# A change to a kernel

A Trainium2 kernel in raw Bass. Each change is traced through the code before it is run; then its result is given, and at the end why.

## The inputs

From the reference program:

~~~python
D_MODEL = 1024
BATCH = 1
SEQ = 256
DEPTH = 2
CHUNK = 64
N_MIXERS = 2
POOL_WINDOWS = (2, 4, 8, 16)
N_POOL_GROUPS = len(POOL_WINDOWS)
POOL_GROUP_DIM = D_MODEL // N_POOL_GROUPS
HEAD_DIM = 64
N_HEADS = D_MODEL // HEAD_DIM
Q_BLOCK = 128
D_FF_DENSE = ((8 * D_MODEL // 3 + 127) // 128) * 128
N_EXPERTS = 8
TOP_K = 2
D_FF_EXPERT = 7 * D_MODEL // 2
RMS_EPS = 1e-6
N_POOL_LAYERS = (DEPTH + 1) // 2
N_ATTN_LAYERS = DEPTH // 2
N_DENSE_LAYERS = (DEPTH + 1) // 2
N_MOE_LAYERS = DEPTH // 2
NEG_INF = -1e30
kernel_name = "hybrid_pool_fox_moe_trunk"
_drawn_inputs = setup_inputs
def setup_inputs(seed: int = 0) -> dict:
    key = jax.random.key(seed)
    ks = jax.random.split(key, 16)
    D, H = D_MODEL, N_HEADS
    def nrm(k, shape, fan_in):
        return jax.random.normal(k, shape, jnp.float32) * (fan_in ** -0.5)
    x = jax.random.normal(ks[0], (BATCH, SEQ, D), jnp.float32)
    norm_g = 1.0 + 0.05 * jax.random.normal(ks[1], (DEPTH, 4, D), jnp.float32)
    pool_w = nrm(ks[2], (N_POOL_LAYERS, N_POOL_GROUPS, POOL_GROUP_DIM, POOL_GROUP_DIM), POOL_GROUP_DIM)
    pool_scale = 1.0 + 0.1 * jax.random.normal(ks[3], (N_POOL_LAYERS, D), jnp.float32)
    attn_w_in = nrm(ks[4], (N_ATTN_LAYERS, D, 3 * D + H), D)
    attn_b_f = 3.0 + 0.5 * jax.random.normal(ks[5], (N_ATTN_LAYERS, H), jnp.float32)
    attn_w_out = nrm(ks[6], (N_ATTN_LAYERS, D, D), D)
    ffn_w_gate = nrm(ks[7], (N_DENSE_LAYERS, D, D_FF_DENSE), D)
    ffn_w_up = nrm(ks[8], (N_DENSE_LAYERS, D, D_FF_DENSE), D)
    ffn_w_down = nrm(ks[9], (N_DENSE_LAYERS, D_FF_DENSE, D), D_FF_DENSE)
    moe_w_router = nrm(ks[10], (N_MOE_LAYERS, D, N_EXPERTS), D)
    moe_w_gate = nrm(ks[11], (N_MOE_LAYERS, N_EXPERTS, D, D_FF_EXPERT), D)
    moe_w_up = nrm(ks[12], (N_MOE_LAYERS, N_EXPERTS, D, D_FF_EXPERT), D)
    moe_w_down = nrm(ks[13], (N_MOE_LAYERS, N_EXPERTS, D_FF_EXPERT, D), D_FF_EXPERT)
    return {"x": x, "norm_g": norm_g, "pool_w": pool_w, "pool_scale": pool_scale,
            "attn_w_in": attn_w_in, "attn_b_f": attn_b_f, "attn_w_out": attn_w_out,
            "ffn_w_gate": ffn_w_gate, "ffn_w_up": ffn_w_up, "ffn_w_down": ffn_w_down,
            "moe_w_router": moe_w_router, "moe_w_gate": moe_w_gate,
            "moe_w_up": moe_w_up, "moe_w_down": moe_w_down}
def setup_inputs(seed=0):
    import zlib
    import numpy as np
    out = dict(_drawn_inputs(seed))
    spreads = {}
    factors = {}
    for name, (base, spread) in spreads.items():
        noise = np.random.default_rng([zlib.crc32(name.encode()), seed]).standard_normal(out[name].shape)
        drawn = base * np.exp(spread * noise) if base else spread * noise
        out[name] = __import__('jax').numpy.asarray(drawn.astype(out[name].dtype))
    for name, factor in factors.items():
        out[name] = (out[name] * factor).astype(out[name].dtype)
    return out
~~~

## The kernel

This version passes the check below. Parts that the changes do not touch are left out, as marked.

~~~python
from contextlib import ExitStack
import numpy as np
import concourse.bass as bass
from concourse import mybir
P = 128
D = 1024
KB = D // P
T = 256
TB = T // P
HALF = 512
POOL_WINDOWS = (2, 4, 8, 16)
POOL_G = len(POOL_WINDOWS)
H = 16
HD = D // H
LO_ROW = 64
F_DENSE = 2816
FG = 256
N_FG = F_DENSE // FG
E = 8
# ... lines 20 to 24 left out
RAW_SLOTS = 10
# ... lines 26 to 29 left out
QK_U0 = V_U0 + 4
OUT_U0 = QK_U0 + H // 2
MOE_U0 = OUT_U0 + 4
# ... lines 33 to 43 left out
C_IDENT = 0
C_ONES = 128
C_TRIS = 256
C_MASK = 384
# ... lines 48 to 54 stand in the diff
    n = 1
    for tb in range(TB):
        for i, to in enumerate((sel, sel2)):
            ops.tensor_scalar(to[:, tb, :], iota, gpos[:, tb, i:i + 1], None, ALU.is_equal).then_inc(chain, 1)
            n += 1
    eng.wait_ge(chain, before + n)
    for tb in range(TB):
        ops.tensor_tensor(gsel[:, tb, :], sel[:, tb, :], gate[:, tb, 0:1].to_broadcast([P, P]),
                          ALU.mult).then_inc(chain, 1)
        n += 1
    eng.wait_ge(chain, before + n)
    ops.tensor_tensor(sel[:, :, :], sel[:, :, :], sel2[:, :, :], ALU.add).then_inc(ready, 1)
    eng.wait_ge(ready, ready_count)
    for tb in range(TB):
# ... lines 69 to 76 left out
def trunk(nc, x_d, norm_g, pool_w, pool_scale, w_in, b_f, w_out, ffn_gate, ffn_up, ffn_down,
# ... lines 78 to 85 left out
    with ExitStack() as ctx:
        def sb(name, shape, dt=f32):
            return ctx.enter_context(nc.sbuf_tensor(name, shape, dt))
        def sem(name):
            return ctx.enter_context(nc.semaphore(name))
# ... lines 91 to 95 left out
        xn = sb("xn", [P, TB, D])
        h_hi = sb("h_hi", [P, KB, T], f32r)
        h_lo = sb("h_lo", [P, KB, T], f32r)
# ... lines 99 to 106 left out
        consts = sb("consts", [P, C_ALL])
        sums = sb("sums", [P, 8, TB, 2])
        root_t = sb("root_t", [P, 5, TB])
        rstd = sb("rstd", [P, 8, TB])
        silu = sb("silu", [P, HALF])
# ... lines 112 to 116 left out
        ctab = sb("ctab", [P, 12, E])
        ahead = sb("ahead", [P, E, E])
        prod = sb("prod", [P, TB, 2, E])
# ... lines 120 to 125 stand in the diff
        with ExitStack() as attn:
            def sa(name, shape, dt=f32):
                return attn.enter_context(nc.sbuf_tensor(name, shape, dt))
            qk = sa("qk", [P, 2 * T])
            logit = sa("logit", [P, 2, 3 * P])
            pT = sa("pT", [P, 2, 3 * P])
            fz = sa("fz", [H, T])
# ... lines 133 to 137 left out
            nmx = sa("nmx", [P, H // 2, 4])
            den = sa("den", [P, H // 2, 4])
            rden = sa("rden", [P, H // 2, 4])
# ... lines 141 to 146 stand in the diff
        gselT = sb("gselT", [P, T])
        sel2 = sb("sel2", [P, TB, P])
        lg = sb("lg", [P, TB, E])
# ... lines 150 to 172 left out
        bank = [ctx.enter_context(nc.psum_tensor(f"bank{i}", [P, HALF], f32)) for i in range(8)]
        ident = consts[:, C_IDENT:C_IDENT + P]
# ... lines 175 to 178 left out
        unit_used = sem("unit_used")
# ... lines 180 to 188 left out
        gain_in = [sem("gain_in0"), sem("gain_in1")]
        out_in = sem("out_in")
# ... lines 191 to 196 stand in the diff
        y0_psum = sem("y0_psum")
        y_done = sem("y_done")
        scale_in = sem("scale_in")
        yg_done = sem("yg_done")
        x_done = sem("x_done")
        silu_done = sem("silu_done")
        act_done = sem("act_done")
        aT_psum = sem("aT_psum")
# ... lines 205 to 213 left out
        v_done = sem("v_done")
        q_done = sem("q_done")
        k_done = sem("k_done")
        s_psum = sem("s_psum")
# ... lines 218 to 255 left out
        def moe_landed(p, j):
            s, places = moe_slot(j), [moe_slot(i) for i in range(ROUND_UNITS)]
            here = 16 * places.count(s)
            before = on_slot[s] if s < RAW_SLOTS else 0
# ... lines 260 to 268 left out
        def u_gate(g):
            return FFN_U0 + (0 if g == 0 else 3 * g - 1 + 0)
        def u_up(g):
            return u_gate(g) + 1
# ... lines 273 to 292 left out
        def sq_at(n, tb):
            if n == 0:
                return tb + 1
# ... lines 296 to 304 stand in the diff
            return slot.rearrange("p (b n) -> p b n", n=n)
        def part(t, s, n):
            return blocks_of(t[:, s, :], n)
        def input_part(t, phase, b):
            if phase == 0:
                return t[:, 2 * b:2 * b + 2, :]
            return t[:, 4 * (b % 2):4 * (b % 2) + 4, (b // 2) * P:(b // 2 + 1) * P]
        def input_bank(phase, b):
            return (3, 7, 1, 2)[b] if phase == 3 and b < 4 else b
        def bank_blocks(phase, b):
            return bank[input_bank(phase, b)][:, :].rearrange("p (b n) -> p b n", n=T if phase == 0 else P)
        block = ctx.enter_context(nc.Block())
        @block.sync
        def _(sp):
            def rows(w, first, blocks, col, n):
                return w[first * P:(first + blocks) * P, col:col + n].rearrange("(b p) n -> p b n", p=P)
            def load(u, src, n):
                if u >= RAW_SLOTS:
                    sp.wait_ge(unit_used, u - RAW_SLOTS + 1)
                sp.dma_start(part(raw, u % RAW_SLOTS, n), src).then_inc(raw_in[u % RAW_SLOTS], 16)
            for tb in range(TB):
                sp.dma_start(x[:, tb, :], x_d[0, tb * P:(tb + 1) * P, :]).then_inc(x_in[tb], 16)
            sp.dma_start(gain[:, 0, :], norm_g[0, 0:1, :].to_broadcast([P, D])).then_inc(gain_first[0], 16)
            sp.dma_start(bands[:, :, :], bands_d).then_inc(bands_in, 16)
# ... lines 329 to 336 stand in the diff
            sp.dma_start(small_w[:, :, H:H + E],
                         w_router[0].rearrange("(k p) n -> p k n", p=P)).then_inc(small_in, 16)
            sp.dma_start(bf[:, :], b_f.rearrange("o h -> h o")).then_inc(small_in, 16)
# ... lines 340 to 388 left out
            def expert_b(p, e):
                gate_e, up_e, down_e = matrix(moe_gate, e), matrix(moe_up, e), matrix(moe_down, e)
                for s in range(-1, N_BG):
                    if s < N_BG - 1:
                        n, blocks = b_cols(s + 1), KB // units_b(s + 1)
# ... lines 394 to 409 left out
            for tb in range(TB):
                for half in range(2):
                    cols = slice(half * HALF, (half + 1) * HALF)
# ... lines 413 to 416 left out
        def _(sc):
# ... lines 418 to 422 left out
            def hi(u):
                split_hi(u % SPLIT_SLOTS, slot_of(u), landed[u],
                         u - SPLIT_SLOTS + 1 if u >= SPLIT_SLOTS else None)
# ... lines 426 to 430 left out
            def post_squares(n, tb, source, ready, squared, after=None):
                sc.wait_ge(*ready)
                for half in range(2):
                    if half == 1 and after is not None:
                        sc.wait_ge(yg_done, after)
                    nc.scalar.activation(squared(tb, half), source(tb, half), ACT.Square,
                                         accum_out=sums[:, n, tb, half:half + 1]).then_inc(sq_done, 1)
            def in_xn(tb, half):
                return xn[:, tb, half * HALF:(half + 1) * HALF]
            def in_v(tb, half):
# ... lines 441 to 443 left out
            def in_y(tb, half):
                return y[:, tb, half * HALF:(half + 1) * HALF]
# ... lines 446 to 466 stand in the diff
            def silu_group(q, used):
                sc.wait_ge(unit_used, used)
# ... lines 469 to 485 stand in the diff
                    hi(u_down(g) + 1)
                else:
                    hi(V_U0)
                    sc.wait_ge(unit_used, u_down(g - 1) + 1)
                    aT_high(g + 1, g + 1)
                    hi(V_U0 + 1)
            def ffn_out(tb, half):
# ... lines 493 to 502 stand in the diff
            sc.wait_ge(fz_done, 1)
# ... lines 504 to 514 stand in the diff
                for i in range(2):
                    sc.wait_ge(pT_psum, 2 * j + i + 1)
                    if j > 0:
                        sc.wait_ge(o_psum, j)
                    nc.scalar.activation(pT[:, i, :], bank[4 + i][:, 0:3 * P], ACT.Copy).then_inc(pT_done, 1)
            def out_hi(j):
                sc.wait_ge(o_psum, j + 1)
# ... lines 522 to 531 stand in the diff
                for i in range(2):
                    for b in range(TB):
                        sc.wait_ge(mx_done, 2 * j + i + 1)
                        nc.scalar.activation(logit[:, i, b * P:(2 * b + 1) * P], logit[:, i, b * P:(2 * b + 1) * P],
                                             ACT.Exp, bias=nmx[:, j, 2 * i + b:2 * i + b + 1],
                                             accum_out=den[:, j, 2 * i + b:2 * i + b + 1]).then_inc(exp_done, 1)
            hi(OUT_U0 + 2)
# ... lines 539 to 553 stand in the diff
            nc.scalar.activation(gtmp[:, :, 1:2], gtmp[:, :, 0:1], ACT.Exp).then_inc(gexp_done, 1)
            nc.scalar.activation(silu[:, 0:1], consts[:, C_ONES:C_ONES + 1], ACT.Silu)
            def he_hi(p, ahead=0):
                for i in range(2):
                    sc.wait_ge(he_psum, p * 3 + (3 * ahead + i + 1))
                    nc.scalar.activation(h_hi[:, 4 * i:4 * i + 4, 0:P], bank_blocks(3, 6 + i),
                                         ACT.Copy).then_inc(he_hi_done, 1)
            he_hi(0)
            hi(MOE_U0 + 3)
            sc.wait_ge(pairs_done, 1)
            pairs = sc.value_load(rtab_i[0:1, 0:1], min_val=PAIRS, max_val=PAIRS + X_PAIRS)
            with sc.Fori(0, pairs) as p:
# ... lines 566 to 569 left out
                def used(j):
# ... lines 571 to 617 left out
        def _(ve):
            steps = [0]
            def link(ins):
                steps[0] += 1
                ins.then_inc(dve, 1)
                ve.wait_ge(dve, steps[0])
# ... lines 624 to 627 left out
            def lo(u):
                split_lo(u % SPLIT_SLOTS, slot_of(u), u + 1)
            def root(n, first, blocks=1):
                m, m4, r, t, p = (root_t[:, i, first:first + blocks] for i in range(5))
                total = sums[:, n, first:first + blocks, 0]
                ve.wait_ge(sq_done, sq_at(n, first + blocks - 1))
                if n % 2:
                    link(nc.vector.tensor_tensor(total, total, sums[:, n, first:first + blocks, 1], ALU.add))
                nc.vector.tensor_scalar(m4, total, 0.25 / D, 0.25 * EPS, ALU.mult, ALU.add)
                link(nc.vector.tensor_scalar(m, total, 1.0 / D, EPS, ALU.mult, ALU.add))
                link(nc.vector.tensor_scalar(r.bitcast(i32), m.bitcast(i32), -0.5, float(0x5F3759DF),
                                             ALU.mult, ALU.add))
                for scaled, op in ((m, "newton"), (m4, None)):
                    if blocks == 1:
                        link(nc.vector.scalar_tensor_tensor(t, r, scaled, r, ALU.mult, ALU.mult))
                    else:
                        link(nc.vector.tensor_tensor(t, r, r, ALU.mult))
                        link(nc.vector.tensor_tensor(t, t, scaled, ALU.mult))
                    if op:
# ... lines 647 to 657 stand in the diff
                gain_landed(n)
                nc.vector.scalar_tensor_tensor(xn[:, tb, :], x[:, tb, :], rstd[:, n, tb:tb + 1],
                                               gain[:, n % 2, :], ALU.mult, ALU.mult).then_inc(xn_done, 1)
            def add_normed(n, tb, scaled):
                nc.vector.scalar_tensor_tensor(x[:, tb, :], scaled[:, tb, :], rstd[:, n, tb:tb + 1], x[:, tb, :],
                                               ALU.mult, ALU.add).then_inc(x_done, 1)
            def scale_bank(n, tb, to, source, ready, beside):
# ... lines 665 to 669 left out
                for half in (1, 0):
                    cols = slice(half * HALF, (half + 1) * HALF)
                    if beside and half == 0:
                        ve.wait_ge(sq_done, sq_at(n, tb) - 1)
                    nc.vector.tensor_tensor(to[:, tb, cols], source(tb, half), gain[:, n % 2, cols],
                                            ALU.mult).then_inc(yg_done, 1)
                yg[0] += 2
            def scaled_ready():
                ve.wait_ge(yg_done, yg[0])
            yg = [0]
# ... lines 680 to 688 stand in the diff
            root(0, 1)
# ... lines 690 to 695 stand in the diff
                    cols = slice(half * HALF, (half + 1) * HALF)
                    nc.vector.tensor_tensor(y[:, tb, cols], bank[4 + 2 * tb + half][:, :], scale[:, cols],
                                            ALU.mult).then_inc(y_done, 1)
            def pooled_gain(tb):
                ve.wait_ge(y_done, 2 * tb + 2)
                nc.vector.tensor_tensor(xn[:, tb, :], y[:, tb, :], gain[:, 1, :], ALU.mult).then_inc(yg_done, 1)
# ... lines 702 to 705 left out
            pooled_gain(0)
            root(1, 0)
# ... lines 708 to 725 stand in the diff
                                        ALU.subtract).then_inc(small_lo, 1)
            def gated(q, used):
                ve.wait_ge(silu_done, q)
# ... lines 729 to 747 stand in the diff
                    lo(V_U0 + 1)
            def ffn_out(tb, half):
                return bank[4 + 2 * tb + half][:, :]
            scale_bank(3, 0, y, ffn_out, (y0_psum, 2), True)
            root(3, 0)
# ... lines 753 to 772 stand in the diff
            ve.wait_ge(fl_done, 1)
            link(nc.vector.tensor_tensor(fz[:, :], fz[:, :], fl[:, :], ALU.add))
            nc.vector.tensor_tensor_scan(ncT[:, :], fz[:, :], fz[:, :], 0.0, ALU.add, ALU.bypass).then_inc(dve, 1)
# ... lines 776 to 780 left out
            nc.vector.tensor_tensor(ncT2[LO_ROW:LO_ROW + H, :], ncT[:, :], ncT2[0:H, :].bitcast(f32),
                                    ALU.subtract).then_inc(ncT_done, 1)
            lo(QK_U0 + 1)
            def out_lo(j):
                ve.wait_ge(o_hi_done, j + 1)
# ... lines 786 to 795 stand in the diff
                    if j > 0:
                        ve.wait_ge(pT_psum, 2 * (j - 1) + i + 1)
# ... lines 798 to 803 left out
                    nc.vector.tensor_scalar(nmx[:, j, 2 * i:2 * i + 2], mx[:, j, 2 * i:2 * i + 2], -1.0, None,
                                            ALU.mult).then_inc(mx_done, 1)
                if j > 0:
                    out_lo(j - 1)
                for i in range(2):
                    ve.wait_ge(exp_done, 4 * j + 2 * i + 2)
                    link(nc.vector.reciprocal(rden[:, j, 2 * i:2 * i + 2], den[:, j, 2 * i:2 * i + 2]))
                    for b in range(TB):
                        lt = logit[:, i, b * P:(2 * b + 1) * P]
                        step = nc.vector.tensor_scalar(lt, lt, rden[:, j, 2 * i + b:2 * i + b + 1], None, ALU.mult)
                    step.then_inc(p_done, 1)
# ... lines 815 to 820 stand in the diff
            iota8 = consts[:, C_IOTA:C_IOTA + E]
            tie, key, place, small, base, cap, big, incl, more, shift, first = (ctab[:, i, :] for i in range(11))
            nc.vector.tensor_scalar(tie, iota8, -1.0, float(E), ALU.mult, ALU.add)
# ... lines 824 to 828 left out
            for i, slots in enumerate((CAP_B, CAP)):
                nc.vector.memset(slots_step[:, i, :, :], float(slots))
            scale_bank(5, 0, v, attn_out, (y0_psum, 3), True)
# ... lines 832 to 852 stand in the diff
            for tb in range(TB):
                step = nc.vector.max_index(topi[:, tb, :], top[:, tb, :], lg[:, tb, :])
            link(step)
            link(nc.vector.tensor_copy(topf[:, :, :], topi[:, :, 0:2]))
            nc.vector.tensor_tensor(gtmp[:, :, 0:1], top[:, :, 1:2], top[:, :, 0:1], ALU.subtract).then_inc(gap_done, 1)
# ... lines 858 to 861 left out
            nc.vector.tensor_tensor(mboth[:, :, :], m12[:, :, 0, :], m12[:, :, 1, :], ALU.add).then_inc(m_done, 1)
            ve.wait_ge(m_done, 1)
            link(nc.vector.tensor_scalar(away[:, :, :], mboth[:, :, 0:1], float(-2 * T), float(2 * T),
                                         ALU.mult, ALU.add))
            ve.wait_ge(gexp_done, 1)
# ... lines 867 to 872 stand in the diff
            link(nc.vector.tensor_tensor(pos0[:, :, :], rank_ps[:, :, 0:1], away[:, :, :], ALU.add))
# ... lines 874 to 877 left out
            def he_lo(p, ahead=0, halves=range(2)):
                for i in halves:
                    ve.wait_ge(he_hi_done, p * 2 + (2 * ahead + i + 1))
                    nc.vector.tensor_tensor(h_lo[:, 4 * i:4 * i + 4, 0:P], bank_blocks(3, 6 + i),
                                            h_hi[:, 4 * i:4 * i + 4, 0:P].bitcast(f32),
                                            ALU.subtract).then_inc(he_lo_done, 1)
# ... lines 884 to 928 left out
            with ve.Fori(0, pairs) as p:
                def lo_e(j):
                    split_lo((MOE_U0 + j) % SPLIT_SLOTS, moe_slot(j), p * ROUND_UNITS + (MOE_U0 + j + 1))
                def used(j):
                    return p * ROUND_UNITS + (MOE_U0 + j + 1)
                def accumulate(scattered):
                    for tb in range(TB):
                        for half in range(2):
                            cols = slice(half * HALF, (half + 1) * HALF)
# ... lines 938 to 990 left out
            for tb in range(TB):
                for half in range(2):
                    cols = slice(half * HALF, (half + 1) * HALF)
                    nc.vector.scalar_tensor_tensor(x[:, tb, cols], xn[:, tb, cols], rstd[:, 7, tb:tb + 1],
                                                   x[:, tb, cols], ALU.mult, ALU.add).then_inc(x_done, 1)
        @block.tensor
        def _(pe):
            mm = nc.tensor.matmul
# ... lines 999 to 1002 left out
            def keep_warm(n, source=ident, to=bank[0]):
                for _ in range(n):
                    mm(to[:, 0:P], source, source, start=True, stop=True)
            def weights(u, n):
                s = u % SPLIT_SLOTS
# ... lines 1008 to 1018 stand in the diff
                for k in range(KB):
                    step = three(to, wide[:, k, 0:n], wide[:, k, n:2 * n], h_hi[:, k, :], h_lo[:, k, :],
                                 k == 0, k == KB - 1)
# ... lines 1022 to 1025 left out
            pe.wait_ge(xn_done, 1)
# ... lines 1027 to 1039 left out
            hi, lo = weights(0, FG)
            for tb in range(TB):
                tok = slice(tb * P, (tb + 1) * P)
                for g in range(POOL_G):
                    if tb == 0:
                        pe.wait_ge(h_lo_done, g + 1)
                    to = bank[4 + 2 * tb + g // 2][:, (g % 2) * FG:(g % 2 + 1) * FG]
                    for i in range(2):
                        k = 2 * g + i
                        step = three(to, h_hi[:, k, tok], h_lo[:, k, tok], hi[:, k, :], lo[:, k, :], i == 0, i == 1)
# ... lines 1050 to 1060 stand in the diff
                    step.then_inc(unit_used, 1)
            def transpose_act(q, sources):
                pe.wait_ge(act_done, q)
                pe.wait_ge(aT_lo_done, q - 1) if not isinstance(q, int) or q > 1 else None
                for i, source in enumerate(sources):
                    step = nc.tensor.transpose(bank[2][:, i * P:(i + 1) * P], source, ident)
# ... lines 1067 to 1074 stand in the diff
                if g < N_FG - 1:
                    pe.wait_ge(silu_done, g + 1)
                    ffn_in(u_gate(g + 1), bank[0])
# ... lines 1078 to 1081 left out
                hi, lo = weights(u_down(g), D)
                for tb in range(TB):
                    for half in range(2):
                        cols = slice(half * HALF, (half + 1) * HALF)
# ... lines 1086 to 1091 left out
                step.then_inc(unit_used, 1)
            def v_unit(i, blocks=range(TB)):
                hi, lo = weights(V_U0 + i, HALF)
                for tb in blocks:
                    tok = slice(tb * P, (tb + 1) * P)
                    for k in range(4):
                        kb = 4 * (i % 2) + k
                        step = three(bank[4 + 2 * (i // 2) + tb][:, :], h_hi[:, kb, tok], h_lo[:, kb, tok],
                                     hi[:, k, :], lo[:, k, :], kb == 0, kb == KB - 1)
                if TB - 1 in blocks:
                    step.then_inc(unit_used, 1)
# ... lines 1103 to 1113 stand in the diff
                for i in range(2):
                    pe.wait_ge(p_done, 2 * j + i + 1)
# ... lines 1116 to 1121 left out
            def head_outputs(j):
                if j > 0:
                    pe.wait_ge(o_lo_done, j)
                for i in range(2):
                    pe.wait_ge(pT_done, 2 * j + i + 1)
                    c = (2 * j + i) * HD
                    to = bank[6][i * HD:(i + 1) * HD, :]
# ... lines 1129 to 1131 left out
            for j in range(H // 2):
                hi, lo = weights(QK_U0 + j, T)
                if j == 0:
                    pe.wait_ge(v_done, 4)
                    pe.wait_ge(heads_in, 16)
                    pe.wait_ge(ncT_done, 1)
                for i in range(2):
                    for k in range(KB):
# ... lines 1140 to 1145 stand in the diff
                pe.wait_ge(q_done, j + 1)
                pe.wait_ge(k_done, j + 1)
# ... lines 1148 to 1163 left out
            def out_part(w, tb):
                hi, lo = weights(OUT_U0 + w, D)
                tok = slice(tb * P, (tb + 1) * P)
                for half in range(2):
                    cols = slice(half * HALF, (half + 1) * HALF)
# ... lines 1169 to 1174 left out
                if tb == 1:
                    step.then_inc(unit_used, 1)
# ... lines 1177 to 1179 left out
            pe.wait_ge(mx_done, H)
# ... lines 1181 to 1183 left out
            out_part(2, 0)
            out_part(1, 1)
# ... lines 1186 to 1196 stand in the diff
            for tb in range(TB):
                step = nc.tensor.transpose(bank[5][:, tb * E:(tb + 1) * E], lgT[:, tb * P:(tb + 1) * P], ident[0:E, 0:E])
# ... lines 1199 to 1201 left out
            ones, before = consts[:, C_ONES:C_ONES + P], consts[:, C_TRIS:C_TRIS + P]
# ... lines 1203 to 1206 left out
            mm(bank[5][:, 2 * E:3 * E], ones, mboth[:, 1, :], start=False, stop=True).then_inc(rank_psum, 1)
            def gather(ready, slots):
                pe.wait_ge(sel_ready, ready)
                for k in range(KB):
                    at = (k % (HALF // slots)) * slots
                    for tb in range(TB):
                        step = mm(bank[6 + k * slots // HALF][:, at:at + slots], xn[:, tb, k * P:(k + 1) * P],
                                  sel[:, tb, 0:slots], start=(tb == 0), stop=(tb == 1))
# ... lines 1215 to 1220 stand in the diff
                pe.wait_ge(lo_ready, p * ROUND_UNITS + (MOE_U0 + j + 1))
                return part(w_hi, s, n), blocks_of(lo_slot(moe_slot(j)), n)
            def expert_in(p, j, to, tokens=None):
                for i in range(2):
                    if tokens is not None:
                        pe.wait_ge(he_lo_done, tokens + i)
                    hi, lo = weights_e(p, j + i, HALF)
# ... lines 1228 to 1231 left out
                    step.then_inc(unit_used, 1)
            pe.wait_ge(silu_done, N_FG)
# ... lines 1234 to 1236 left out
            with pe.Fori(0, pairs) as p:
# ... lines 1238 to 1272 left out
                for g in range(N_EG):
# ... lines 1274 to 1287 left out
                    for i in range(2):
                        hi, lo = weights_e(p, j_down(g) + i, D)
                        for half in range(2):
                            cols = slice(half * HALF, (half + 1) * HALF)
# ... lines 1292 to 1328 left out
                with pe.If(p < pairs - 1):
                    pe.wait_ge(silu_done, q0 + ELEMENTWISE)
# ... lines 1331 to 1333 left out
                for tb in range(TB):
                    if tb == 1:
                        pe.wait_ge(he_lo_done, p * 2 + 4)
                    for half in range(2):
                        rows_t = slice(half * CAP_B, (half + 1) * CAP_B)
                        mm(bank[4 + 2 * tb + half][:, :], gselT[rows_t, tb * P:(tb + 1) * P], ye[rows_t, 0:HALF],
# ... lines 1340 to 1351 stand in the diff
            for tb in range(TB):
                nc.gpsimd.memset(y[:, tb, :], 0.0).then_inc(acc_done, 1)
# ... lines 1354 to 1360 left out
            for tb in range(TB):
                for i, to in enumerate((gsel, sel2)):
                    nc.gpsimd.tensor_tensor(to[:, tb, :], to[:, tb, :], gate[:, tb, i:i + 1].to_broadcast([P, P]),
                                            ALU.mult).then_inc(pool_step, 1)
# ... lines 1365 to 1417 left out
~~~

## The check

Each version is built for the chip and then run in the instruction-level simulator with its race detector on. The run must end, and the outputs must be finite and agree with the reference within bounds. A version can fail by a data race, a semaphore race, a deadlock, NaN or inf, wrong values, a read of memory that it has not written, or a refusal by the build. The simulator fills memory that was never written with NaN and refuses most reads of bytes that still belong to an earlier tile. The race detector takes semaphore waits and drains, with what follows from them, as order. Queue order serves between TensorE's matmuls and transposes, except in the row-tile case below; on another engine it does not order a compute instruction's write after an earlier compute instruction's read, whatever the distance. It also counts as data races, when nothing orders them, two engines on one PSUM bank and 32-partition quadrant, reads included; two matmuls from different row tiles of one tiling mode into one bank and quadrant; and two Pool instructions in which different Q7 cores both read or both write the same 16 partitions, the cores being counted from each operand's start partition. A wait on an engine's compute instruction covers its earlier compute instructions. Most reads of SBUF or PSUM bytes last written under another tensor's name are refused, padding included.

## Change 1, to the kernel above

~~~diff
--- before.py
+++ after.py
@@ -48,7 +48,7 @@
 C_IOTA = 768
 C_ALL = 896
 WARM_START = 24
-WARM = (32, 30, 10, 8, 28, 8)
+WARM = (14, 8, 18, 8, 5, 8, 9, 2, 5, 2)
 def select(eng, ops, chain, before, gpos, gpos_next, step, gate, sel, sel2, gsel, iota, ready,
            ready_count, done, ALU):
     ops.tensor_tensor(gpos_next[:, :, :], gpos[:, :, :], step, ALU.subtract).then_inc(chain, 1)
@@ -120,6 +120,7 @@
         wf2 = sb("wf2", [P, KB, 2 * H], f32r)
         wr2 = sb("wr2", [P, KB, 2 * E], f32r)
         bf = sb("bf", [H, 1])
+        gain_t = sb("gain_t", [P, 3, KB])
         with nc.sbuf_tensor("bands", [P, POOL_G, 3 * P], f32) as bands, \
                 nc.sbuf_tensor("scale", [P, D], f32) as scale:
             pass
@@ -141,6 +142,7 @@
             head_row = sa("head_row", [LO_ROW + H, H, P], f32r)
             o_lo = sa("o_lo", [P, KB, T], f32r)
             v = sa("v", [P, TB, D])
+            rstd_row = sa("rstd_row", [P, T])
         ye = sb("ye", [P, D])
         sel = sb("sel", [P, TB, P])
         gsel = sb("gsel", [P, TB, P])
@@ -191,6 +193,11 @@
         sq_done = sem("sq_done")
         dve = sem("dve")
         xn_done = sem("xn_done")
+        gain_t_in = sem("gain_t_in")
+        rstd_done = sem("rstd_done")
+        diag_done = sem("diag_done")
+        row_psum = sem("row_psum")
+        q_psum = sem("q_psum")
         tr_done = sem("tr_done")
         h_hi_done = sem("h_hi_done")
         h_lo_done = sem("h_lo_done")
@@ -296,9 +303,7 @@
             if n == 7:
                 return 20 + 2 * tb + 2
             before, pre = 2 + 6 * ((n - 1) // 2), n % 2 == 0
-            if n in (3, 4):
-                return before + (4 + tb + 1 if pre else 2 * tb + 2)
-            return before + 3 * tb + (3 if pre else 2)
+            return before + (4 + tb + 1 if pre else 2 * tb + 2)
         def slot_of(u):
             return u % RAW_SLOTS if u < MOE_U0 else moe_slot(u - MOE_U0)
         def blocks_of(slot, n):
@@ -329,8 +334,12 @@
             load(0, pool_w[0].rearrange("g (b p) n -> p (g b) n", p=P), FG)
             sp.dma_start(scale[:, :], pool_scale.to_broadcast([P, D])).then_inc(scale_in, 16)
             sp.dma_start(gain[:, 1, :], norm_g[0, 1:2, :].to_broadcast([P, D])).then_inc(gain_first[1], 16)
+            load(1, rows(ffn_gate[0], 0, KB, 0, FG), FG)
             sp.dma_start(consts[:, :], consts_d).then_inc(consts_in, 16)
-            load(1, rows(ffn_gate[0], 0, KB, 0, FG), FG)
+            for i, n in enumerate((2, 4, 6)):
+                sp.dma_start(gain_t[:, i, :],
+                             norm_g[n // 4, n % 4, :].rearrange("(k p) -> p k", p=P),
+                             allow_slow_non_contiguous=True).then_inc(gain_t_in, 16)
             load(2, rows(ffn_up[0], 0, KB, 0, FG), FG)
             sp.dma_start(small_w[:, :, 0:H],
                          w_in[0, :, 3 * D:3 * D + H].rearrange("(k p) n -> p k n", p=P)).then_inc(small_in, 16)
@@ -446,21 +455,29 @@
             def input_hi(phase, blocks=range(TB)):
                 for b in [2 * tb + i for tb in blocks for i in range(2)]:
                     sc.wait_ge(tr_done, 4 * phase + b + 1)
-                    nc.scalar.activation(input_part(h_hi, phase, b), bank_blocks(phase, b),
-                                         ACT.Copy).then_inc(h_hi_done, 1)
+                    if phase == 0:
+                        nc.scalar.activation(input_part(h_hi, phase, b), bank_blocks(phase, b),
+                                             ACT.Copy).then_inc(h_hi_done, 1)
+                        continue
+                    for k in range(4):
+                        g = 4 * (b % 2) + k
+                        step = nc.scalar.activation(input_part(h_hi, phase, b)[:, k, :], bank_blocks(phase, b)[:, k, :],
+                                                    ACT.Copy, scale=gain_t[:, phase - 1, g:g + 1])
+                    step.then_inc(h_hi_done, 1)
             for tb in range(TB):
                 sc.wait_ge(x_in[tb], 16)
                 squares(0, tb)
             hi(0)
             input_hi(0)
+            hi(1)
             post_squares(1, 0, in_y, (y_done, 2), in_v)
-            hi(1)
+            hi(2)
+            sc.wait_ge(gain_t_in, 48)
+            input_hi(1, [0])
+            post_squares(1, 1, in_y, (y_done, 4), in_v)
             squares(2, 0)
-            post_squares(1, 1, in_y, (y_done, 4), in_v)
-            hi(2)
-            input_hi(1, [0])
+            input_hi(1, [1])
             squares(2, 1)
-            input_hi(1, [1])
             sc.wait_ge(small_in, 48)
             nc.scalar.activation(wf2[:, :, 0:H], small_w[:, :, 0:H], ACT.Copy).then_inc(small_hi, 1)
             nc.scalar.activation(wr2[:, :, 0:E], small_w[:, :, H:H + E], ACT.Copy).then_inc(small_hi, 1)
@@ -469,17 +486,26 @@
                 if q is not None:
                     sc.wait_ge(act_done, q)
                 nc.scalar.activation(silu[:, :], bank[0][:, :], ACT.Silu).then_inc(silu_done, 1)
+            def silu_dense(q, used):
+                sc.wait_ge(unit_used, used)
+                if q is not None:
+                    sc.wait_ge(act_done, q)
+                for tb in range(TB):
+                    cols = slice(tb * FG, (tb + 1) * FG)
+                    step = nc.scalar.activation(silu[:, cols], bank[0][:, cols], ACT.Silu, scale=rstd[:, 2, tb:tb + 1])
+                step.then_inc(silu_done, 1)
             def aT_high(hi_count, q):
                 sc.wait_ge(aT_psum, q)
                 nc.scalar.activation(aT_hi[:, :], bank[2][:, :],
                                      ACT.Copy).then_inc(aT_hi_done, 1)
             hi(3)
-            silu_group(None, u_gate(0) + 1)
+            sc.wait_ge(rstd_done, 2)
+            silu_dense(None, u_gate(0) + 1)
             for g in range(N_FG):
                 if g < N_FG - 1:
                     hi(u_up(g + 1))
                     hi(u_down(g))
-                    silu_group(g + 1, u_gate(g + 1) + 1)
+                    silu_dense(g + 1, u_gate(g + 1) + 1)
                     if g > 0:
                         sc.wait_ge(unit_used, u_down(g - 1) + 1)
                     aT_high(g + 1, g + 1)
@@ -493,10 +519,10 @@
                 return bank[4 + 2 * tb + half][:, :]
             post_squares(3, 0, ffn_out, (y0_psum, 2), in_xn, after=3)
             post_squares(3, 1, ffn_out, (unit_used, V_U0), in_xn)
+            input_hi(2, [0])
             squares(4, 0)
-            input_hi(2, [0])
+            input_hi(2, [1])
             squares(4, 1)
-            input_hi(2, [1])
             hi(V_U0 + 2)
             hi(V_U0 + 3)
             hi(QK_U0)
@@ -504,11 +530,12 @@
             nc.scalar.activation(fe[:, :], fe[:, :], ACT.Exp, scale=-1.0).then_inc(fe_done, 1)
             sc.wait_ge(fe_done, 1)
             nc.scalar.activation(fl[:, :], fe[:, :], ACT.Ln, bias=1.0).then_inc(fl_done, 1)
+            sc.wait_ge(rstd_done, 4)
             for half in range(2):
                 sc.wait_ge(unit_used, V_U0 + 2 * half + 2)
                 for tb in range(TB):
                     nc.scalar.activation(v[:, tb, half * HALF:(half + 1) * HALF], bank[4 + 2 * half + tb][:, :],
-                                         ACT.Copy).then_inc(v_done, 1)
+                                         ACT.Copy, scale=rstd[:, 4, tb:tb + 1]).then_inc(v_done, 1)
                 if half == 0:
                     hi(QK_U0 + 1)
             def pT_copy(j):
@@ -522,10 +549,6 @@
                 nc.scalar.activation(o_hi[:, j, :], bank[6][:, 0:T], ACT.Copy).then_inc(o_hi_done, 1)
             for j in range(H // 2):
                 hi(QK_U0 + j + 2)
-                sc.wait_ge(unit_used, QK_U0 + j + 1)
-                if j > 0:
-                    sc.wait_ge(s_psum, 2 * j)
-                nc.scalar.activation(qk[:, 0:T], bank[0][:, 0:T], ACT.Copy, scale=HD ** -0.5).then_inc(q_done, 1)
                 if j > 0:
                     pT_copy(j - 1)
                     out_hi(j - 1)
@@ -539,15 +562,15 @@
             pT_copy(H // 2 - 1)
             out_hi(H // 2 - 1)
             hi(OUT_U0 + 3)
+            hi(MOE_U0)
             def attn_out(tb, half):
                 return bank[(3, 7, 1, 2)[2 * tb + half]][:, :]
             post_squares(5, 0, attn_out, (y0_psum, 3), in_xn, after=7)
+            input_hi(3, [0])
             squares(6, 0)
             post_squares(5, 1, attn_out, (unit_used, MOE_U0), in_xn, after=9)
-            input_hi(3, [0])
+            input_hi(3, [1])
             squares(6, 1)
-            hi(MOE_U0)
-            input_hi(3, [1])
             for j in range(1, 3):
                 hi(MOE_U0 + j)
             sc.wait_ge(gap_done, 1)
@@ -647,11 +670,17 @@
                         link(nc.vector.scalar_tensor_tensor(r, t, -3.0, r, ALU.add, ALU.mult))
                 link(nc.vector.tensor_scalar(p, t, -3.0 / 16, 5.0 / 8, ALU.mult, ALU.add))
                 link(nc.vector.tensor_tensor(p, p, t, ALU.mult))
-                link(nc.vector.scalar_tensor_tensor(rstd[:, n, first:first + blocks], p, -15.0 / 16, r,
-                                                    ALU.add, ALU.mult))
+                last = nc.vector.scalar_tensor_tensor(rstd[:, n, first:first + blocks], p, -15.0 / 16, r,
+                                                      ALU.add, ALU.mult)
+                if n in (2, 4, 6):
+                    last.then_inc(rstd_done, 1)
+                else:
+                    link(last)
             def gain_landed(n):
                 if n < 2:
                     ve.wait_ge(gain_first[n], 16)
+                elif n == 6:
+                    ve.wait_ge(gain_in[0], 16)
                 else:
                     ve.wait_ge(gain_in[n % 2], 16 * (n // 2))
             def norm_x(n, tb):
@@ -680,9 +709,18 @@
             def input_lo(phase, blocks=range(TB)):
                 for b in [2 * tb + i for tb in blocks for i in range(2)]:
                     ve.wait_ge(h_hi_done, 4 * phase + b + 1)
-                    nc.vector.tensor_tensor(input_part(h_lo, phase, b), bank_blocks(phase, b),
-                                            input_part(h_hi, phase, b).bitcast(f32),
-                                            ALU.subtract).then_inc(h_lo_done, 1)
+                    if phase == 0:
+                        nc.vector.tensor_tensor(input_part(h_lo, phase, b), bank_blocks(phase, b),
+                                                input_part(h_hi, phase, b).bitcast(f32),
+                                                ALU.subtract).then_inc(h_lo_done, 1)
+                        continue
+                    for k in range(4):
+                        g = 4 * (b % 2) + k
+                        step = nc.vector.scalar_tensor_tensor(
+                            input_part(h_lo, phase, b)[:, k, :], bank_blocks(phase, b)[:, k, :],
+                            gain_t[:, phase - 1, g:g + 1], input_part(h_hi, phase, b)[:, k, :].bitcast(f32),
+                            ALU.mult, ALU.subtract)
+                    step.then_inc(h_lo_done, 1)
             nc.vector.memset(silu[:, :], 1.0).then_inc(ones_done, 1)
             root(0, 0)
             norm_x(0, 0)
@@ -690,6 +728,7 @@
             norm_x(0, 1)
             lo(0)
             input_lo(0)
+            lo(1)
             def pooled(tb):
                 ve.wait_ge(*((y0_psum, 1), (unit_used, 1))[tb])
                 for half in range(2):
@@ -708,18 +747,16 @@
             scaled_ready()
             add_normed(1, 0, xn)
             pooled(1)
-            root(2, 0)
-            norm_x(2, 0)
-            lo(1)
+            ve.wait_ge(gain_t_in, 48)
             input_lo(1, [0])
             pooled_gain(1)
             root(1, 1)
             scaled_ready()
             add_normed(1, 1, xn)
             lo(2)
+            input_lo(1, [1])
+            root(2, 0)
             root(2, 1)
-            norm_x(2, 1)
-            input_lo(1, [1])
             for i, (wide, at, n) in enumerate(((wf2, 0, H), (wr2, H, E))):
                 ve.wait_ge(small_hi, i + 1)
                 nc.vector.tensor_tensor(wide[:, :, n:2 * n], small_w[:, :, at:at + n], wide[:, :, 0:n].bitcast(f32),
@@ -729,19 +766,30 @@
                 ve.wait_ge(unit_used, used)
                 ve.wait_ge(aT_psum, q - 1) if not isinstance(q, int) or q > 1 else None
                 nc.vector.tensor_tensor(act[:, :], silu[:, :], bank[1][:, :], ALU.mult).then_inc(act_done, 1)
+            def gated_dense(q, used):
+                ve.wait_ge(silu_done, q)
+                ve.wait_ge(unit_used, used)
+                if q > 1:
+                    ve.wait_ge(aT_psum, q - 1)
+                for tb in range(TB):
+                    cols = slice(tb * FG, (tb + 1) * FG)
+                    step = nc.vector.scalar_tensor_tensor(act[:, cols], bank[1][:, cols], rstd[:, 2, tb:tb + 1],
+                                                          silu[:, cols], ALU.mult, ALU.mult)
+                step.then_inc(act_done, 1)
             def aT_low(q):
                 ve.wait_ge(aT_hi_done, q)
                 nc.vector.tensor_tensor(aT_lo[:, :], bank[2][:, :], aT_hi[:, :].bitcast(f32),
                                         ALU.subtract).then_inc(aT_lo_done, 1)
             lo(3)
-            gated(1, u_up(0) + 1)
+            ve.wait_ge(rstd_done, 2)
+            gated_dense(1, u_up(0) + 1)
             for g in range(N_FG):
                 if g < N_FG - 1:
                     lo(u_up(g + 1))
                     lo(u_down(g))
                     aT_low(g + 1)
                     lo(u_down(g) + 1)
-                    gated(g + 2, u_up(g + 1) + 1)
+                    gated_dense(g + 2, u_up(g + 1) + 1)
                 else:
                     lo(V_U0)
                     aT_low(g + 1)
@@ -753,20 +801,25 @@
             scaled_ready()
             add_normed(3, 0, y)
             scale_bank(3, 1, y, ffn_out, None, False)
-            root(4, 0)
-            norm_x(4, 0)
+            input_lo(2, [0])
             root(3, 1)
-            input_lo(2, [0])
             scaled_ready()
             add_normed(3, 1, y)
-            root(4, 1)
-            norm_x(4, 1)
             input_lo(2, [1])
             lo(V_U0 + 2)
+            root(4, 0)
+            root(4, 1)
+            ve.wait_ge(rstd_done, 4)
+            for tb in range(TB):
+                nc.vector.tensor_scalar(act[:, tb * P:(tb + 1) * P], ident, rstd[:, 4, tb:tb + 1], None,
+                                        ALU.mult).then_inc(diag_done, 1)
             lo(V_U0 + 3)
+            ve.wait_ge(row_psum, 1)
+            link(nc.vector.tensor_copy(rstd_row[:, :], bank[3][:, 0:T]))
             ve.wait_ge(small_in, 48)
             ve.wait_ge(f_psum, 1)
-            link(nc.vector.tensor_scalar(fz[:, :], bank[2][0:H, 0:T], bf[:, 0:1], None, ALU.add))
+            link(nc.vector.tensor_tensor(fz[:, :], bank[2][0:H, 0:T], rstd_row[0:H, :], ALU.mult))
+            link(nc.vector.tensor_scalar(fz[:, :], fz[:, :], bf[:, 0:1], None, ALU.add))
             nc.vector.scalar_tensor_tensor(fe[:, :], fz[:, :], -1.0, fz[:, :], ALU.mult, ALU.max).then_inc(fz_done, 1)
             link(nc.vector.tensor_scalar(fz[:, :], fz[:, :], -1.0, 0.0, ALU.mult, ALU.max))
             lo(QK_U0)
@@ -786,10 +839,13 @@
                 nc.vector.tensor_tensor(o_lo[:, j, :], bank[6][:, 0:T], o_hi[:, j, :].bitcast(f32),
                                         ALU.subtract).then_inc(o_lo_done, 1)
             for j in range(H // 2):
-                ve.wait_ge(unit_used, QK_U0 + j + 1)
+                ve.wait_ge(q_psum, j + 1)
                 if j > 0:
                     ve.wait_ge(s_psum, 2 * j)
-                nc.vector.tensor_copy(qk[:, T:2 * T], bank[3][:, 0:T]).then_inc(k_done, 1)
+                nc.vector.scalar_tensor_tensor(qk[:, 0:T], bank[0][:, 0:T], HD ** -0.5, rstd_row[:, :], ALU.mult,
+                                               ALU.mult).then_inc(q_done, 1)
+                ve.wait_ge(unit_used, QK_U0 + j + 1)
+                nc.vector.tensor_tensor(qk[:, T:2 * T], bank[3][:, 0:T], rstd_row[:, :], ALU.mult).then_inc(k_done, 1)
                 lo(QK_U0 + j + 2)
                 for i in range(2):
                     ve.wait_ge(s_psum, 2 * j + i + 1)
@@ -815,6 +871,7 @@
             lo(OUT_U0 + 2)
             out_lo(H // 2 - 1)
             lo(OUT_U0 + 3)
+            lo(MOE_U0)
             def attn_out(tb, half):
                 return bank[(3, 7, 1, 2)[2 * tb + half]][:, :]
             iota = consts[:, C_IOTA:C_IOTA + P]
@@ -832,21 +889,24 @@
             root(5, 0)
             scaled_ready()
             add_normed(5, 0, v)
-            root(6, 0)
-            norm_x(6, 0)
+            input_lo(3, [0])
             scale_bank(5, 1, v, attn_out, (unit_used, MOE_U0), True)
             root(5, 1)
             scaled_ready()
             add_normed(5, 1, v)
-            input_lo(3, [0])
+            root(6, 0)
+            input_lo(3, [1])
+            ve.wait_ge(rstd_done, 5)
+            norm_x(6, 0)
             root(6, 1)
-            norm_x(6, 1)
-            input_lo(3, [1])
-            lo(MOE_U0)
             ve.wait_ge(lgT_psum, 1)
             nc.vector.tensor_copy(lgT, bank[4][0:E, 0:T]).then_inc(lgT_done, 1)
             ve.wait_ge(lg_psum, 1)
-            link(nc.vector.tensor_copy(lg[:, :, :], bank[5][:, 0:TB * E].rearrange("p (b e) -> p b e", e=E)))
+            ve.wait_ge(rstd_done, 6)
+            for tb in range(TB):
+                step = nc.vector.tensor_scalar(lg[:, tb, :], bank[5][:, tb * E:(tb + 1) * E], rstd[:, 6, tb:tb + 1], None,
+                                               ALU.mult)
+            link(step)
             for tb in range(TB):
                 step = nc.vector.max(top[:, tb, :], lg[:, tb, :])
             link(step)
@@ -867,6 +927,7 @@
             link(nc.vector.tensor_scalar(gtmp[:, :, 2:3], gtmp[:, :, 1:2], 1.0, None, ALU.add))
             link(nc.vector.reciprocal(gate[:, :, 0:1], gtmp[:, :, 2:3]))
             link(nc.vector.tensor_tensor(gate[:, :, 1:2], gate[:, :, 0:1], gtmp[:, :, 1:2], ALU.mult))
+            norm_x(6, 1)
             ve.wait_ge(rank_psum, 1)
             rank_ps = bank[5][:, 0:TB * E].rearrange("p (b e) -> p b e", e=E)
             count = bank[5][:, TB * E:(TB + 1) * E]
@@ -1008,11 +1069,11 @@
                 pe.wait_ge(lo_ready, u + 1)
                 return part(w_hi, s, n), blocks_of(lo_slot(slot_of(u)), n)
             def input_transposed(phase, tb):
-                pe.wait_ge(xn_done, 2 * phase + tb + 1)
+                pe.wait_ge(x_done, 2 * (phase - 1) + tb + 1)
                 for i in range(2):
                     for k in range(4):
                         c = (4 * i + k) * P
-                        step = nc.tensor.transpose(bank[input_bank(phase, 2 * tb + i)][:, k * P:(k + 1) * P], xn[:, tb, c:c + P],
+                        step = nc.tensor.transpose(bank[input_bank(phase, 2 * tb + i)][:, k * P:(k + 1) * P], x[:, tb, c:c + P],
                                                    ident)
                     step.then_inc(tr_done, 1)
             def three_t(to, wide, n):
@@ -1050,11 +1111,13 @@
                 step.then_inc((y0_psum, unit_used)[tb], 1)
             pe.wait_ge(consts_in, 16)
             keep_warm(WARM[0])
-            def ffn_in(u, to, blocks=range(TB)):
+            def ffn_in(u, to, blocks=range(TB), fresh=False):
                 hi, lo = weights(u, FG)
                 for tb in blocks:
                     tok = slice(tb * P, (tb + 1) * P)
                     for k in range(KB):
+                        if fresh and k % 4 == 0:
+                            pe.wait_ge(h_lo_done, 4 + 2 * tb + k // 4 + 1)
                         step = three(to[:, tb * FG:(tb + 1) * FG], h_hi[:, k, tok], h_lo[:, k, tok],
                                      hi[:, k, :], lo[:, k, :], k == 0, k == KB - 1)
                 if TB - 1 in blocks:
@@ -1067,8 +1130,8 @@
                 step.then_inc(aT_psum, 1)
             for tb in range(TB):
                 input_transposed(1, tb)
-                pe.wait_ge(h_lo_done, 4 + 2 * tb + 2)
-                ffn_in(u_gate(0), bank[0], [tb])
+                keep_warm(WARM[6 + tb], to=bank[3])
+                ffn_in(u_gate(0), bank[0], [tb], True)
                 ffn_in(u_up(0), bank[1], [tb])
             pe.wait_ge(x_done, 2)
             for g in range(N_FG):
@@ -1103,11 +1166,18 @@
             keep_warm(WARM[1])
             for tb in range(TB):
                 input_transposed(2, tb)
+                keep_warm(WARM[8 + tb], to=bank[3 - 3 * tb])
+                pe.wait_ge(h_lo_done, 2 * 4 + 2 * tb + 1)
+                v_unit(0, [tb])
                 pe.wait_ge(h_lo_done, 2 * 4 + 2 * tb + 2)
-                v_unit(0, [tb])
                 v_unit(1, [tb])
             pe.wait_ge(small_lo, 2)
             three_t(bank[2][0:H, 0:T], wf2, H).then_inc(f_psum, 1)
+            for tb in range(TB):
+                pe.wait_ge(diag_done, tb + 1)
+                step = mm(bank[3][:, tb * P:(tb + 1) * P], consts[:, C_ONES:C_ONES + P], act[:, tb * P:(tb + 1) * P],
+                          start=True, stop=True)
+            step.then_inc(row_psum, 1)
             v_unit(2)
             v_unit(3)
             def heads_transposed(j):
@@ -1140,6 +1210,8 @@
                         cols = slice(i * P, (i + 1) * P)
                         step = three(bank[3 * i][:, 0:T], hi[:, k, cols], lo[:, k, cols],
                                      h_hi[:, k, :], h_lo[:, k, :], k == 0, k == KB - 1)
+                    if i == 0:
+                        step.then_inc(q_psum, 1)
                 step.then_inc(unit_used, 1)
                 if j > 0:
                     heads_transposed(j - 1)
@@ -1186,11 +1258,11 @@
             pe.wait_ge(o_lo_done, H // 2)
             out_part(3, 0)
             out_part(2, 1)
+            input_transposed(3, 0)
             out_part(3, 1)
-            keep_warm(WARM[2])
-            input_transposed(3, 0)
+            keep_warm(WARM[2], to=bank[5])
+            input_transposed(3, 1)
             keep_warm(WARM[4], to=bank[5])
-            input_transposed(3, 1)
             pe.wait_ge(h_lo_done, 4 * 4)
             three_t(bank[4][0:E, 0:T], wr2, E).then_inc(lgT_psum, 1)
             pe.wait_ge(lgT_done, 1)
@@ -1215,6 +1287,7 @@
                     if at + slots == HALF:
                         step.then_inc(he_psum, 1)
             keep_warm(WARM[3])
+            pe.wait_ge(xn_done, 4)
             gather(2, CAP)
             def weights_e(p, j, n):
                 s = (MOE_U0 + j) % SPLIT_SLOTS
@@ -1340,12 +1413,12 @@
                            start=True, stop=True).then_inc(sc_psum, 1)
         @block.gpsimd
         def _(po):
-            free = {2: (xn_done, 2), 3: (x_done, 2), 4: (xn_done, 4), 5: (x_done, 4), 6: (xn_done, 6), 7: (x_done, 6)}
-            for n in range(2, 8):
+            free = {3: (x_done, 2), 6: (xn_done, 2), 5: (x_done, 4), 7: (x_done, 6)}
+            for n in (6, 3, 5, 7):
                 po.wait_ge(*free[n])
                 po.dma_start(gain[:, n % 2, :],
                              norm_g[n // 4, n % 4:n % 4 + 1, :].to_broadcast([P, D])).then_inc(gain_in[n % 2], 16)
-                if n == 2:
+                if n == 6:
                     po.wait_ge(y_done, 4)
                     po.dma_start(head_row[:, :, :], heads_d.bitcast(f32r)).then_inc(heads_in, 16)
             po.wait_ge(unit_used, MOE_U0)
~~~

### Trace

1. Hunks, in order.
- `WARM`: ten counts, with `WARM[6..9]` = 9, 2, 5, 2.
- New SBUF: `gain_t` (96 bytes per partition) and `rstd_row` (1 KiB). New semaphores: `gain_t_in`, `rstd_done`, `diag_done`, `row_psum`, `q_psum`.
- `sq_at`: one formula for n = 1..6.
- Sync: unit 1 load moved, three `gain_t` loads added.
- Scalar: `input_hi` scales by gain per block; squares and inputs reordered; `silu_dense`; `v` scaled by rstd; q copy removed; `hi(MOE_U0)` earlier.
- Vector: `root` increments `rstd_done` for 2, 4, 6; `input_lo` scaled; `gated_dense`; `diag` into `act`; `rstd_row` from bank 3; q and k scaled; `lg` scaled; `norm_x(6, ...)` moved.
- Tensor: transposes read `x` after `x_done`; `fresh` waits; extra `keep_warm` on banks 3, 0 and 5; diag matmuls; `q_psum`; an `xn_done` wait.
- Pool: gain loads only for 6, 3, 5, 7.

2. Space and new names. Growth is at most about 1.1 KiB and the total cannot be formed from the printed lines. `gain_t` is written by three DMAs of 16, and both readers wait `gain_t_in` 48, the full count. `rstd_row` is written by the linked `tensor_copy` from `bank[3][:, 0:T]` before `fz` reads it.

3. Gain slots. n = 6 goes into slot 0 after `xn_done` 2, when both `norm_x(0, ...)` have finished. Slot 1 takes n = 3, 5, 7 after `x_done` 2, 4, 6, and `gain_landed` asks for 16·(n // 2) = 16, 32, 48. For n = 6 it asks for 16 on `gain_in[0]`, the only load there. These counts agree.

4. Diag. Does writing `act` collide with the last `transpose_act`? Vector has passed `aT_low(11)`, which waits `aT_hi_done` 11, itself behind `aT_psum` 11, so the transposes are done. The matmuls wait `diag_done` 1 and 2, and Vector waits `row_psum` before reading bank 3. The read of bank 3 is closed by `ve.wait_ge(row_psum, 1)`.

5. Phase 1 on TensorE, tb = 0. `input_transposed(1, 0)` waits `x_done` 1 and writes banks `input_bank(1, 0)` = 0 and `input_bank(1, 1)` = 1. Then `keep_warm(9, to=bank[3])` runs. Bank 3 last held phase 0's b = 3, whose low part is counted by `h_lo_done` 4, and the pool matmuls wait `h_lo_done, g + 1` up to 4. Bank 0 is then overwritten by the gate matmul after `h_lo_done` 5 and bank 1 by the up matmul after 6, each after its reader. Clean.

6. Phase 1, tb = 1. `input_transposed(1, 1)` waits `x_done` 2 and writes b = 2 into bank 2 and b = 3 into bank 3, since `input_bank` returns `b` for any phase but 3. The last transpose into bank 3 raises `tr_done` to 8. The next line is `keep_warm(WARM[6 + tb], to=bank[3])` with `WARM[7]` = 2: two matmuls `mm(to[:, 0:P], source, source, start=True, stop=True)` on `bank[3][:, 0:128]`.
Does any wait stand between them and the readers? ScalarE waits only `tr_done` 4·1 + 3 + 1 = 8, then reads all four blocks of bank 3; VectorE reads them after `h_hi_done` 8. TensorE's next wait on `h_lo_done` is inside `ffn_in`, after the warm matmuls. `tr_done` covers instructions up to the transpose and none after it. So the warm writes and ScalarE's read of bank 3 are unordered. The Trainium skill's PSUM page calls a TensorE write beside another engine's access to the same bank and quadrant a collision, which the hardware does not arbitrate.
The bytes also matter: block k = 0 of b = 3, columns 512..639 of token block 1, would be replaced by the identity, because TensorE writes land in issue order per that page.

7. Phase 2. `to=bank[3 - 3 * tb]` gives bank 3 for tb = 0, before its transpose, and bank 0 for tb = 1. Bank 0's phase 2 readers are done by `h_lo_done` 10, waited for `v_unit(1, [0])`. This place holds, in contrast with step 6.

8. Phase 3 warm matmuls go to bank 5; the transposes use banks 3, 7, 1, 2. No overlap there.

9. Squares counts. Phase 1: two for n = 0, then (1, 0) brings 4, (1, 1) brings 6, and the two n = 2 squares 7 and 8. The new formula gives `sq_at(1, 1)` = 2 + 4 = 6, `sq_at(2, 0)` = 7 and `sq_at(2, 1)` = 8. Correct. Phase 3/4: before = 8, and ScalarE does (3, 0), (3, 1), (4, 0), (4, 1): 10, 12, 13, 14, matching.

10. n = 5 and 6: before = 14. ScalarE's order is `post_squares(5, 0)` (15, 16), `input_hi(3, [0])`, `squares(6, 0)` (17), `post_squares(5, 1)` (18, 19), `input_hi(3, [1])`, `squares(6, 1)` (20). The formula gives `sq_at(5, 1)` = 18, but its second half is counted at 19. `root(5, 1)` reads `sums[:, 5, 1, 1]` after waiting 18, so ScalarE's accumulator write of it is not covered.
Also `scale_bank(5, 1, ..., True)` waits `sq_at - 1` = 17 before half 0, which `squares(6, 0)` alone meets; ScalarE may still be reading that half's bank. The old formula gave 14 + 3 + 2 = 19. A second unordered pair.

11. Deadlock check. `input_transposed(3, 0)` before `out_part(3, 1)` waits `x_done` 5, which needs block 0 of the attention output through `y0_psum` 3; the line raising that is left out, but `out_part(3, 0)` precedes it. `q_psum` follows the i = 0 matmuls and needs no later Vector work. `input_lo(1, [0])` needs `h_hi_done` 6, which ScalarE reaches before `post_squares(1, 1)`. No cycle in the printed lines.

12. Operands. The scalar operands are `[P, 1]` slices of SBUF, and the new fused instructions each take one PSUM tensor input. No refusal shows.

13. Weighing. Step 6 comes first in time and holds on any schedule: TensorE writes bank 3 after signalling its readers, with no wait back. Identity values would also damage the result, but the unordered access is met where it occurs. Step 10 adds another race later. The forecast is a data race, on bank 3 in phase 1.

Verdict before the run: it fails with a data race (chance of passing: 3 in 100).

### Result

The version failed with a data race.

~~~text
PsumBankConflict: PSUM bank conflict (core 0): Activation READ(bank3) and the earlier PE WRITE(bank3) both use PSUM bank 3, partitions 0-31, and nothing orders them: the earlier instruction is PE instruction #177 and engine Activation is only synchronized with PE instructions through #175.
Prior Instruction I-3274 :  PE Matmult out=[dt.float32@bank3_set:[[512, 128], [1, 128]]] in=[dt.float32@consts_set:[[896, 128], [1, 128]], dt.float32@consts_set:[[896, 128], [1, 128]]] start_tensor_calc=True stop_tensor_calc=True tile_size=(128, 128) tile_position=(0, 0) 
Current Instruction I-902 : ACT Activation wait:S[tr_done]>=8 out=[dt.float32r@h_hi_set+1152:[[2048, 128], [1, 128]]] in=[dt.float32@bank3_set:[[512, 128], [1, 128]], 0, dt.float32@gain_t_set+4:[[24, 128], [1, 1]], 0] func=ActivationFunctionType.Copy 
~~~

## Trying a fix

Step 6: PE #177 is a warm matmul on `bank3` after #175; ScalarE's read waits only `tr_done` 8. Bank 4 is free once `x_done` 2 holds. Step 10's miscount in `sq_at(5, 1)` is mended too, by moving `squares(6, 0)` behind `post_squares(5, 1, ...)`.

~~~diff
--- before.py
+++ after.py
@@ -568,6 +568,6 @@
             post_squares(5, 0, attn_out, (y0_psum, 3), in_xn, after=7)
             input_hi(3, [0])
+            post_squares(5, 1, attn_out, (unit_used, MOE_U0), in_xn, after=9)
             squares(6, 0)
-            post_squares(5, 1, attn_out, (unit_used, MOE_U0), in_xn, after=9)
             input_hi(3, [1])
             squares(6, 1)
@@ -1131,5 +1131,5 @@
             for tb in range(TB):
                 input_transposed(1, tb)
-                keep_warm(WARM[6 + tb], to=bank[3])
+                keep_warm(WARM[6 + tb], to=bank[3 + tb])
                 ffn_in(u_gate(0), bank[0], [tb], True)
                 ffn_in(u_up(0), bank[1], [tb])
~~~

VectorE reads bank 4 in `pooled(0)`, before the additions counted by `x_done` 2, so the warm matmuls follow its last reader. The moved squares give counts 17 and 18 for n = 5, block 1, then 19 and 20, as `sq_at` says. VectorE reaches `root(6, 0)` only after `add_normed(5, 1, v)`, so no cycle arises. A fault in left-out lines remains the risk; passing is likely. Chance of passing: 85 in 100.

The patched version passed the check.

The run confirms that both hunks pass together; neither was tested alone, so the `squares(6, 0)` hunk is not proven needed, and the patched version was not run on a chip. The patch cures the write after the transposes and keeps the change's warm matmuls. It gives up placing `squares(6, 0)` ahead of the wait for `unit_used`. An `sq_at` that gives 19 for n = 5, block 1 would have kept that order.

## Why change 1 failed

The rule that decides, from the check: two engines on one PSUM bank and quadrant need an order, and a wait on an engine's compute instruction covers its earlier compute instructions, none after it. The Trainium skill's PSUM page calls the same case a hardware collision. Before the change, TensorE went from `input_transposed(1, tb)` straight to its wait on `h_lo_done`, with no warm matmul between.

A chip would likely be harmed (not run). If the accesses overlap, the collision can corrupt data. If the warm matmuls land before ScalarE's read, the identity replaces columns 512..639 of token block 1.

The trace in hindsight. The forecast was right, and step 6 decided it. Step 10 recounts correctly: squares for (5, 1) end at 19 and the failing formula gives 18, while the half 0 wait is 17, which `squares(6, 0)` alone meets. No run showed that second fault, and the patched version does not have it: there the squares for (5, 1) end at 18, which the formula gives. Step 11 leaned on a left-out line for the raising of `y0_psum`; the patched version ran to its end, though with `squares(6, 0)` placed later. It also passed with the lines of steps 2, 3, 4, 7, 8 and 12 unchanged. Step 12 is too broad on one point: the scalar of the new q product is the immediate `HD ** -0.5`, not a `[P, 1]` slice, which changes nothing in the forecast.

To carry over. When filler matmuls are added, check that no other engine may still access their target bank and quadrant, or that a wait for its last access stands before them. After transposes into that bank, the semaphore on the last transpose does not cover later TensorE writes. When squares are reordered between layers, recount every `sq_at` value against the new ScalarE order.
